# A change to a kernel

A Trainium2 kernel in Tile. Each change is traced through the code before it is run; then its result is given, and at the end why.

## The inputs

From the reference program:

~~~python
D_MODEL = 1024
BATCH = 1
SEQ = 256
DEPTH = 1
SSD_EXPAND = 2
SSD_D_INNER = SSD_EXPAND * D_MODEL
SSD_HEAD_DIM = 64
SSD_HEADS = SSD_D_INNER // SSD_HEAD_DIM
SSD_GROUPS = 4
SSD_HEADS_PER_GROUP = SSD_HEADS // SSD_GROUPS
SSD_STATE = 128
SSD_CONV = 4
SSD_CHUNK = 128
SSD_CONV_CH = SSD_D_INNER + 2 * SSD_GROUPS * SSD_STATE
SSD_DT_MIN = 0.001
SSD_DT_MAX = 0.1
DA_HEAD_DIM = 64
DA_HEADS = D_MODEL // (2 * DA_HEAD_DIM)
DA_V_DIM = 2 * DA_HEAD_DIM
DA_WIDTH = DA_HEADS * 2 * DA_HEAD_DIM
Q_BLOCK = 128
N_BRANCH = 2
D_FF = 2816
EPS = 1e-6
IN_SIZES = [SSD_D_INNER, SSD_CONV_CH, SSD_HEADS, DA_WIDTH, DA_WIDTH, DA_WIDTH, N_BRANCH * D_MODEL]
D_IN_PROJ = sum(IN_SIZES)
IN_SPLITS = np.cumsum(IN_SIZES)[:-1].tolist()
kernel_name = "hybrid_ssd_diffattn_macaron_block"
~~~

The reference program's inputs, by name, type and shape:

~~~text
x: float32 [1, 256, 1024]
ffn1_pre_g: float32 [1, 1024]
ffn1_w_gate: float32 [1, 1024, 2816]
ffn1_w_up: float32 [1, 1024, 2816]
ffn1_w_down: float32 [1, 2816, 1024]
ffn1_post_g: float32 [1, 1024]
mix_pre_g: float32 [1, 1024]
w_in: float32 [1, 1024, 10272]
gate_b: float32 [1, 2048]
ssd_conv_w: float32 [1, 4, 3072]
ssd_conv_b: float32 [1, 3072]
ssd_dt_bias: float32 [1, 32]
ssd_A_log: float32 [1, 32]
ssd_D: float32 [1, 32]
ssd_norm_g: float32 [1, 2048]
ssd_w_branch: float32 [1, 2048, 1024]
da_lambda_q1: float32 [1, 64]
da_lambda_k1: float32 [1, 64]
da_lambda_q2: float32 [1, 64]
da_lambda_k2: float32 [1, 64]
da_subln_g: float32 [1, 128]
da_w_branch: float32 [1, 1024, 1024]
w_out: float32 [1, 1024, 1024]
mix_post_g: float32 [1, 1024]
ffn2_pre_g: float32 [1, 1024]
ffn2_w_gate: float32 [1, 1024, 2816]
ffn2_w_up: float32 [1, 1024, 2816]
ffn2_w_down: float32 [1, 2816, 1024]
ffn2_post_g: float32 [1, 1024]
~~~

## The kernel

This version passes the check below. Parts that the changes do not touch are left out, as marked.

~~~python
from contextlib import ExitStack
import concourse.bass as bass
import concourse.tile as tile
from concourse import mybir
from concourse._compat import with_exitstack
F32 = mybir.dt.float32
F32R = mybir.dt.float32r
AF = mybir.ActivationFunctionType
ALU = mybir.AluOpType
AX = mybir.AxisListType
SILU = "silu_and_others"
EXP_LN = "natural_log_exp_and_others"
SIGMOID = "sigmoid_and_others"
P = 128
T = 256
D = 1024
FF = 2816
KD = D // P
EPS = 1e-6
H_SSD = 32
H_ATT = 8
NEG = -1e30
K4_BUFS = 29
K3_BUFS = 4
K2_BUFS = 7
RAW_BUFS = 3
H_PAD, ACS_PAD = 32, 0
AHEAD = 3
WARM = 6
FILL = 2
TAIL = 3
BG_US = 3.15
# ... lines 33 to 39 stand in the diff
@with_exitstack
def tile_hybrid_layer(ctx: ExitStack, tc: tile.TileContext, x, ffn1_pre_g, ffn1_w_gate, ffn1_w_up,
                      ffn1_w_down, ffn1_post_g, mix_pre_g, w_in, gate_b, ssd_conv_w, ssd_conv_b,
                      ssd_dt_bias, ssd_A_log, ssd_D, ssd_norm_g, ssd_w_branch, da_lambda_q1,
                      da_lambda_k1, da_lambda_q2, da_lambda_k2, da_subln_g, da_w_branch, w_out,
                      mix_post_g, ffn2_pre_g, ffn2_w_gate, ffn2_w_up, ffn2_w_down, ffn2_post_g, out):
    nc = tc.nc
    const = ctx.enter_context(tc.tile_pool(name="const", bufs=1))
    sb = ctx.enter_context(tc.tile_pool(name="sb", bufs=1))
    ps = ctx.enter_context(tc.tile_pool(name="ps", bufs=1, space=bass.MemoryType.PSUM))
    dram = ctx.enter_context(tc.tile_pool(name="dram", bufs=1, space=bass.MemoryType.DRAM))
    def k4(shape, name, dt=F32):
        return sb.tile(shape, dt, tag="k4", name=name, bufs=K4_BUFS)
    def k3(shape, name, dt=F32):
        return sb.tile(shape, dt, tag="k3", name=name, bufs=K3_BUFS)
    def k2(shape, name, dt=F32):
        return sb.tile(shape, dt, tag="k2", name=name, bufs=K2_BUFS)
    def jk(shape, name):
        return sb.tile(shape, F32, tag="jk", name=name, bufs=2)
    def tiny(n, name):
        return sb.tile([P, n], F32, tag=f"tiny{n}", name=name, bufs=10 if n > 4 else 16)
    def pj(name):
        return ps.tile([P, 512], F32, tag="pj", name=name, bufs=3)
    def pjt(name):
        return pj(name).rearrange("p (m t) -> p m t", m=2)
    def bg(shape, name):
        return ps.tile(shape, F32, tag="bg", name=name, bufs=5)
    class Quad:
        PLAIN = {1: 0, 2: 2, 3: 3}
        SUMS = {5: (1, 0), 6: (3, 5), 7: (3, 1), 4: (2, 6)}
        def __init__(self, i, products, homes=None):
            self.i, self.sums, self.products, self.homes = i, {}, products, homes
            self.uses = [[p for p in products if p in (1, 5)], [p for p in products if p in (5, 7)],
                         [p for p in products if p in (2, 4)], [p for p in products if p in (3, 6, 7)]]
        def quarter(self, n, p):
            self.uses[n].remove(p)
            return raws[self.i + n // 2][:, :, (n % 2) * 512:(n % 2 + 1) * 512]
        def give_back(self):
            for j in range(2):
                if raws[self.i + j] is not None and not self.uses[2 * j] and not self.uses[2 * j + 1]:
                    raws[self.i + j] = None
                    refill()
        def sum_of(self, p):
            if p not in self.sums:
                n, m = self.SUMS[p]
                m = self.sum_of(m) if p in (6, 4) else self.quarter(m, p)
                t = self.homes(p) if self.homes else k4([P, 2, 512], f"wt{self.i}{p}")
                nc.vector.tensor_sub(t, self.quarter(n, p), m)
                self.sums[p] = t
            return self.sums[p]
        def split(self, p):
            load_to(self.i + 2)
            hi = k4([P, 2, 512], f"wqh{self.i}{p}", F32R)
            src = self.quarter(self.PLAIN[p], p) if p in self.PLAIN else self.sum_of(p)
            nc.scalar.copy(hi, src)
            rest = self.products[self.products.index(p) + 1:]
            for later in rest[:1] + tuple(q for q in rest[1:2] if p == 3 and q == 4):
                if later in self.SUMS:
                    self.sum_of(later)
            lo = k4([P, 2, 512], f"wql{self.i}{p}", F32R)
            nc.vector.tensor_sub(lo, src, hi.bitcast(F32))
            self.give_back()
            return lambda kt: hi[:, kt, :], lambda kt: lo[:, kt, :]
    class Stored(Quad):
        def __init__(self, i, products, at):
            self.i, self.products, self.at = i, products, at
            self.uses = [[p for p in products if at[p][0] == n] for n in range(4)]
        def split(self, p):
            n, part = self.at[p]
            load_to(self.i + n + 1)
            src = part(raws[self.i + n])
            hi, lo = (k4([P, 2, 512], f"wq{x_}{self.i}{p}", F32R) for x_ in "hl")
            nc.scalar.copy(hi, src)
            nc.vector.tensor_sub(lo, src, hi.bitcast(F32))
            self.uses[n].remove(p)
            if not self.uses[n]:
                raws[self.i + n] = None
                refill()
            return lambda kt: hi[:, kt, :], lambda kt: lo[:, kt, :]
    chunks, units, homes = [], [], {}
# ... lines 120 to 135 left out
    def stored_quad(w, k0, products, tag):
        n, first = len(units), len(chunks)
        sums = products[1:3] + products[5:] if products[1] == 6 else products[3:]
        store = dram.tile([P, 4, D], F32, name=f"sums_{tag}{k0}")
        at, todo = {}, [1, 2, *sums[::2]] if sums[0] == 5 else [1, sums[0], 2, sums[2]]
        for i, p in enumerate(todo):
# ... lines 142 to 147 left out
            else:
                j = sums.index(p)
                homes[len(chunks)] = tag
                chunk(store[:, j:j + 2, :], [P, 2, D])
                for o in range(2):
                    at[sums[j + o]] = (i, lambda r, o=o: r[:, o, :].rearrange("p (k c) -> p k c", k=2))
# ... lines 154 to 156 left out
        return w, k0, sums, store
    def stored_sums(w, k0, sums, store):
# ... lines 159 to 163 left out
        for p, n, a, b in ((5, 0, 1, 0), (7, 1, 3, 1), (6, 3, 3, 0), (4, 2, 2, 3)):
            nc.vector.tensor_sub(t[n], t[a], t[b])
            nc.gpsimd.dma_start(store[:, sums.index(p), :], t[n].rearrange("p k c -> p (k c)"))
            yield
    down, QUADS, stored = {}, {}, {}
    for tag, plan in DOWN.items():
        QUADS[tag] = [int(c) for c in plan if c.isdigit()]
        rest = [j for j in range(FF // T) if j // 2 not in QUADS[tag]]
        down[tag] = []
        for i, c in enumerate(plan.replace(" ", "")):
            if c in "qQ":
                down[tag].append((c, int(plan.replace(" ", "")[i + 1])))
            elif c == "p":
                down[tag].append(("p", rest.pop(0)))
    w_in2 = w_in[0]
    Z0, XS0, B0, C0, DT0, Q0, KK0, V0, G0 = 0, 2048, 4096, 4608, 5120, 5152, 6176, 7200, 8224
    def ffn_chunks(tag, wg, wu, wd):
# ... lines 181 to 186 left out
        for kind, j in down[tag]:
            products = LAST if j == QUADS[tag][-1] else FIRST
            if kind == "q":
                quad(wd[0], j * 2 * T, products)
            elif kind == "Q":
# ... lines 192 to 194 left out
    ffn_chunks("f1", ffn1_w_gate, ffn1_w_up, ffn1_w_down)
# ... lines 196 to 204 left out
    for c in range(4):
        t_chunk(w_in2, 0, Q0 + c * T)
# ... lines 207 to 226 left out
    ffn_chunks("f2", ffn2_w_gate, ffn2_w_up, ffn2_w_down)
# ... lines 228 to 230 left out
    def behind(m, what):
        if normed[what] is not None:
# ... lines 233 to 235 left out
    def refill():
        while len(raws) < len(chunks):
            at_home = lambda i: (homes.get(i) is None) == (homes.get(len(raws)) is None)
            if sum(r is not None and at_home(i) for i, r in enumerate(raws)) >= (2 if len(raws) in homes else RAW_BUFS):
# ... lines 240 to 243 left out
    def load_to(n, half_way=None):
        while len(raws) < min(n, len(chunks)):
# ... lines 246 to 255 left out
            for j in range(0, shape[1], nj):
                if half_way is not None and j == shape[1] // 2:
# ... lines 258 to 279 left out
    def split_by_hand(i):
# ... lines 281 to 289 left out
        def done():
            raws[i] = None
            load_to(i + 1 + RAW_BUFS)
        return hi, lo, done
    def split_to(n):
        while len(splits) < min(n, len(units)):
            of, p = units[len(splits)]
            if p is not None:
# ... lines 298 to 301 left out
    def ahead_of(i, n):
        n *= 4
        while n > 0 and i < len(units):
            n -= 4 if units[i][1] is None else 1
            i += 1
        return i
    def take(ahead=AHEAD):
# ... lines 309 to 313 left out
        if p is not None:
# ... lines 315 to 321 left out
    def mm_t(acc, w, act, k0=0, first=True, last=True, ks=range(KD)):
        (wh, wl), (ah, al, _) = w, act
        acc = acc if isinstance(acc, list) else [acc[:, m, :] for m in range(2)]
        for m in range(2):
            cs = slice(m * P, (m + 1) * P)
            for j in ks:
                nc.tensor.matmul(acc[m], wh(j)[:, cs], ah(k0 + j), start=first and j == ks[0], stop=False)
                nc.tensor.matmul(acc[m], wh(j)[:, cs], al(k0 + j), start=False, stop=False)
            for j in ks:
                nc.tensor.matmul(acc[m], wl(j)[:, cs], ah(k0 + j), start=False, stop=last and j == ks[-1])
    def mm_part(acc, w, act, m, part, first):
        (wh, wl), (ah, _, ahl) = w, act
        to, w_, x_ = (acc, wh, ahl) if part == "hi" else (acc[:, :T], wl, ah)
        for j in range(KD):
            nc.tensor.matmul(to, w_(j)[:, m * P:(m + 1) * P], x_(j), start=first and j == 0,
                             stop=not first and j == KD - 1, skip_group_check=True)
    def taken_from(acc, dst, scale=None):
        if scale is None:
# ... lines 340 to 358 left out
    def mm_nat(acc, w, act, k0, first, last, late):
        (wh, wl), (ah, al) = w, act
        pairs = [(ah, wh), (al, wh), (ah, wl)] if late == "w" else [(ah, wh), (ah, wl), (al, wh)]
        terms = [(p, j) for j in range(4) for p in pairs[:2]] if late == "w" else \
            [(p, j) for p in pairs[:2] for j in range(4)]
        terms += [(pairs[2], j) for j in range(4)]
        for i, ((a, b), j) in enumerate(terms):
            nc.tensor.matmul(acc, a(k0 + j), b(j), start=first and i == 0, stop=last and i == 11)
    def mm_both(accs, w, acts, k0, first, last, between={}, by_pairs=False):
        wh, wl = w
        of = lambda n, w_, j: [(b, acts[b][n], w_, j) for b in range(2)]
        los = [of(0, wl, j) for j in range(4)]
        if by_pairs:
            terms = []
            for j in (0, 2):
                terms += of(0, wh, j) + of(0, wh, j + 1) + of(1, wh, j) + of(1, wh, j + 1) + los[j] + los[j + 1]
        else:
            his = [[(b, a, wh, j) for b in range(2) for a in acts[b]] for j in range(4)]
            terms = his[0] + his[1] + los[0] + his[2] + los[1] + his[3] + los[2] + los[3]
        for i, (b, x_, w_, j) in enumerate(terms):
            nc.tensor.matmul(accs[b], x_(k0 + j), w_(j), start=first and j == 0 and w_ is wh and x_ is acts[b][0],
                             stop=last and j == 3 and w_ is wl)
# ... lines 381 to 390 left out
    def act(*args, **kw):
        a = nc.scalar.activation(*args, **kw)
        if act_fence[0] is not None:
# ... lines 394 to 447 left out
    for name, v in (("mx", mix_pre_g), ("f2", ffn2_pre_g),
# ... lines 449 to 491 left out
        return lambda j: parts[j // 4][0][:, j % 4, :], lambda j: parts[j // 4][1][:, j % 4, :]
    def square(ss, b, q, tag, eng=None):
        src = h[:, b, halves[q]]
        if eng is nc.vector:
            nc.vector.scalar_tensor_tensor(jk([P, 512], f"sq_{tag}{b}{q}"), src, 1.0 / D, src, ALU.mult,
                                           ALU.mult, accum_out=ss[:, q:q + 1])
        else:
            sum_sq(ss[:, q:q + 1], src, 1.0, f"sq_{tag}{b}{q}")
    def rms(b, tag):
        ss = tiny(2, f"ss_{tag}{b}")
        for q in range(2):
            square(ss, b, q, tag)
        return rstd_of(ss, 1.0, f"r_{tag}{b}")
    def unit(b, q, r, tag, eng):
        un = k2([P, 512], f"un_{tag}{b}{q}")
        last_unit[0] = eng.tensor_scalar(un, h[:, b, halves[q]], r, None, ALU.mult).ins
        return un
    def diag(r, tag):
        dr = k2([P, P], f"dr_{tag}")
        last_pool[0] = nc.gpsimd.tensor_scalar(dr, ident, r, None, ALU.mult).ins
        return dr
    def on_rows(rb, dr, tag):
        nc.tensor.matmul(rb, ones, dr, start=True, stop=True)
        rbs = k2([P, P], f"rbs_{tag}")
        nc.scalar.copy(rbs, rb)
        return rbs
    def rescaled(pus, rbs, g, tag):
        out = []
        for q in range(2):
            us = k2([P, 4, P], f"us_{tag}{q}")
            for i in range(4):
                nc.vector.scalar_tensor_tensor(us[:, i, :], pus[q][:, i, :], g(q * 4 + i), rbs, ALU.mult,
                                               ALU.mult)
            out.append(us)
        return out
    def set_u(b, us):
        for q in range(2):
            split(*in_u(b)(q), us[q])
    def norm_half(n, b, q, acc, pg, fold, tag, cs=slice(0, 512)):
        if "ss" not in n:
            n["ss"] = tiny(2, f"sp_{tag}{b}")
        sum_sq(n["ss"][:, q:q + 1], acc[:, cs], fold, f"jp_{tag}{b}{q}")
        if q == 0 and fold > 1.0:
            n["e"] = tiny(1, f"ep_{tag}{b}")
            nc.vector.tensor_scalar(n["e"], n["ss"][:, 0:1], fold * EPS, None, ALU.add)
        if ("og", q) not in n:
            n["og", q] = k2([P, 512], f"og_{tag}{b}{q}")
        n["mul"] = nc.vector.tensor_tensor(n["og", q][:, cs], acc[:, cs], pg[:, halves[q]][:, cs], ALU.mult).ins
    def norm_quarters(n, b, q, acc, pg, fold, tag, parts, tail):
        ss, e = tiny(1, f"sq_{tag}{b}"), tiny(1, f"eq_{tag}{b}")
        og = n["og", q] = k2([P, 512], f"og_{tag}{b}{q}")
        def add(i):
            return nc.vector.tensor_tensor(acc[:, parts[i]], tail[i], acc[:, parts[i]], ALU.add)
        def gain(i):
            return nc.vector.tensor_tensor(og[:, parts[i]], acc[:, parts[i]], pg[:, halves[q]][:, parts[i]], ALU.mult)
        add(0)
        sum_sq(ss, acc[:, parts[0]], fold, f"jq_{tag}{b}{q}")
        act(e, ss, AF.Identity, bias=n["e"])
        n["e"] = e
        first = gain(0)
        tc.add_manual_dep(add(1).ins, first.ins.name, order, reason="the third quarter first")
        last = acc[:, parts[1]]
        nc.vector.scalar_tensor_tensor(jk([P, 512], f"jp_{tag}{b}{q}")[:, :256], last, fold / D, last, ALU.mult,
                                       ALU.mult, accum_out=n["ss"][:, q:q + 1])
        gain(1)
    def rstd_act(ss, e, name):
        r = tiny(1, name)
        act(r, ss[:, 1:2], AF.Ln, bias=e)
        act(r, r, AF.Exp, scale=-0.5)
        return r
    def norm_end(n, b, fold, tag):
        if fold > 1.0:
            r = rstd_act(n["ss"], n["e"], f"rp_{tag}{b}")
            n["exp"] = act_last[0]
        else:
            r = rstd_of(n["ss"], fold, f"rp_{tag}{b}")
        for q in range(2):
            hq = h[:, b, halves[q]]
            n["h"] = nc.vector.scalar_tensor_tensor(hq, n["og", q], r, hq, ALU.mult, ALU.add).ins
    def load_gain(v, name):
# ... lines 572 to 578 stand in the diff
        held = []
        def one(i, w, parts, late=True, others=True, cs=slice(0, 512), to=None):
            wh, wl = w
            for kt in range(2):
                ah, al = acts[2 * pairs[i] + kt]
                for b, qs in parts:
                    ts = slice(b * P, (b + 1) * P)
                    for x_, w_ in ((ah, wh), (al, wh), (ah, wl)):
                        if not (late if kt == 1 and w_ is wl else others):
                            continue
                        for q in qs:
# ... lines 590 to 596 stand in the diff
                    begun()
        for i in range(n):
            w = take(min(n - i, AHEAD))
            if i < n - TAIL:
                one(i, w, ((0, (0, 1)), (1, (0, 1))))
            else:
                held.append((i, w))
        taken_all()
        own_order(PE)
        for q in range(2):
            for i, w in held:
                one(i, w, ((0, (q,)),), late=not norms or q == 1 or i < n - 1)
                if norms and q == 1 and i == n - TAIL:
                    one(*held[-1], ((0, (0,)),), others=False)
                    half(0, 0)
                    normed["lo"] = norms[0]["mul"]
            if not norms or q == 1:
                half(0, q)
        ready(0)
        split_to(ahead_of(taken[0], AHEAD - 2))
        if norms:
            normed["lo"] = norms[0]["h"]
        split_to(ahead_of(taken[0], AHEAD - 1))
        for q in range(2):
            for i, w in held:
                if q == 1 and i == n - TAIL + (1 if norms else 0):
                    turned()
                if quarters and q == 1 and i == n - 1:
                    for cs, to in zip(quarters, tail):
                        one(i, w, ((1, (q,)),), cs=cs, to=to)
                else:
                    one(i, w, ((1, (q,)),))
            half(1, q)
        if not norms:
            split_to(ahead_of(taken[0], AHEAD))
        ready(1)
        if norms:
            if len(splits) < len(units):
                steps = split_steps()
                normed["lo"] = norms[1]["mul"]
                next(steps)
                normed.update(lo=norms[1]["h"], cast=norms[1]["exp"])
                for _ in steps:
                    pass
            normed.update(unit_done)
    def sums_of(g, even, odd):
        bs = (slice(0, P), slice(P, T))
        v = k4([P, 4, 2, P], f"sv{g}")
        full = g in (0, 3)
        hi, lo = ((k4 if full else k3)([P, 4 if full else 3, 2, P], f"s{n}{g}", F32R) for n in "hl")
        more = None if full else k2([P, 2, 2, P], f"s4{g}", F32R)
        nc.vector.tensor_tensor(v[:, 0], even[:, :, bs[1]], odd[:, :, bs[1]], ALU.add)
        nc.vector.tensor_sub(v[:, 2], even[:, :, bs[0]], even[:, :, bs[1]])
        nc.vector.tensor_sub(v[:, 1], v[:, 0], even[:, :, bs[0]])
        nc.vector.tensor_sub(v[:, 3], odd[:, :, bs[0]], v[:, 1])
        if full:
            split(hi, lo, v)
            return tuple([x_[:, i] for i in range(4)] for x_ in (hi, lo))
        split(hi, lo, v[:, 0:3])
        split(more[:, 0], more[:, 1], v[:, 3])
        return ([hi[:, i] for i in range(3)] + [more[:, 0]], [lo[:, i] for i in range(3)] + [more[:, 1]])
    def of_piece(p, kt, acts, sh, sl):
        if p in (1, 2, 4):
            k, b = {1: (0, 0), 2: (2, 0), 4: (2, 1)}[p]
            return [x_[:, b * P:(b + 1) * P] for x_ in acts[k + kt]]
        return [x_[{5: 0, 6: 1, 7: 2, 3: 3}[p]][:, kt, :] for x_ in (sh, sl)]
    def mm_mixed(acts, sums, turn_next, half, done, turned):
        at = {1: "a", 6: "a", 7: "a", 4: "a", 2: "b", 5: "d", 3: "d"}
        banks = {"a": pj("acc_mxa")}
        begun = set()
        sh, sl = sums
        p1, u2, p5, c4 = (k2([P, 512], f"{n}_mx") for n in ("p1", "u2", "p5", "c4"))
        def mm(o, x_, w_, stop):
            nc.tensor.matmul(banks[o], x_, w_, start=o not in begun, stop=stop, skip_group_check=True)
            begun.add(o)
        def piece(p, w):
            o, (wh, wl) = at[p], w
            if o not in banks:
                banks[o] = bg([P, 512], f"acc_mx{o}")
            for kt in range(2):
                ah, al = of_piece(p, kt, acts[:4], sh, sl)
                for x_, w_ in ((ah, wh), (al, wh), (ah, wl)):
                    mm(o, x_, w_(kt), kt == 1 and w_ is wl and p in (1, 5, 6, 7))
        def plain(b, q, i):
            o, (wh, wl) = (("b", "d"), ("a", "e"))[b][q], ws[i]
            for kt in range(2):
                ah, al = (x_[:, b * P:(b + 1) * P] for x_ in acts[4 + 2 * i + kt])
                for x_, w_ in ((ah, wh), (al, wh), (ah, wl)):
                    mm(o, x_, w_(kt)[:, halves[q]], i == 1 and kt == 1 and w_ is wl)
        split_to(taken[0] + 8)
        piece(1, take(0))
        nc.scalar.copy(p1, banks["a"])
        piece(2, take(0))
        piece(6, take(0))
        nc.scalar.copy(u2, banks["a"])
        turn_next()
        split_to(taken[0] + 6)
        piece(5, take(0))
        nc.scalar.copy(p5, banks["d"])
        turn_next()
        w3, w7 = take(0), take(0)
        ws = [take(0) for _ in range(2)]
        w4 = take(0)
        plain(0, 0, 0)
        piece(3, w3)
        split_to(taken[0] + 1)
        steps = split_steps()
        next(steps)
        plain(0, 1, 0)
        plain(0, 0, 1)
        half(0, 0, banks["b"], p1)
        plain(0, 1, 1)
        half(0, 1, banks["d"], u2)
        normed["lo"] = done(0)
        for _ in steps:
            pass
        piece(7, w7)
        nc.vector.tensor_tensor(c4, banks["a"], p5, ALU.add)
        banks["e"] = pj("acc_mxe")
        plain(1, 1, 0)
        plain(1, 1, 1)
        half(1, 1, banks["e"], c4)
        turned()
        piece(4, w4)
        for i in range(2):
            plain(1, 0, i)
        half(1, 0, banks["a"], None)
        normed["lo"] = done(1)
    def mm_quads(acts, sums, tag):
        bank = {p: bg([P, 512], f"acc_{tag}p{p}") for p in (2, 3, 5, 4, 8)}
        bank.update({p: pj(f"acc_{tag}p{p}") for p in (1, 6, 7)})
        acc = [[bank[2], bank[3]], [bank[4], bank[8]]]
        begun, n_quads = set(), max(n for n, (kind, j) in enumerate(down[tag]) if kind in "qQ") + 1
        opened.add(tag)
        refill()
        of_quads = down[tag][:n_quads]
        def mm(p, x_, w_, last):
            nc.tensor.matmul(bank[p], x_, w_, start=p not in begun, stop=last and p in (1, 5, 6, 7))
            begun.add(p)
        for n, (kind, j) in enumerate(of_quads):
            last = n == n_quads - 1
            if kind == "p":
                wh, wl = take()
                for kt in range(2):
                    ah, al = acts[2 * j + kt]
                    for b in range(2):
                        ts = slice(b * P, (b + 1) * P)
                        for x_, w_ in ((ah, wh), (al, wh), (ah, wl)):
                            for q in range(2):
                                p = ((2, 3), (4, 8))[b][q]
                                mm(p, x_[:, ts], w_(kt)[:, halves[q]], False)
                continue
            sh, sl = sums[j]
            for p in LAST if last else FIRST:
                wh, wl = take()
                for kt in range(2):
                    ah, al = of_piece(p, kt, acts[4 * j:4 * j + 4], sh, sl)
                    for x_, w_ in ((ah, wh), (al, wh), (ah, wl)):
                        mm(p, x_, w_(kt), last and kt == 1 and w_ is wl)
            sums[j] = None
        p1, u2, u3, u4, c4 = (k2([P, 512], f"{n}_{tag}") for n in ("p1", "u2", "u3", "u4", "c4"))
        add = lambda o, a, b: nc.vector.tensor_tensor(o, a, b, ALU.add)
        def combine():
            nc.scalar.copy(p1, bank[1])
            m = add(u2, bank[6], p1)
            tc.add_manual_dep(m.ins, last_wlo[0].name, order, reason="behind the last chunk's weights")
# ... lines 763 to 769 stand in the diff
            new_u(tag)
            self.to0 = in_u(0)
            self.left, self.r0 = [], None
        def block0(self):
            for q in range(2):
                self.turn0(q)
            if self.r0 is None:
                self.r0 = rms(0, self.tag)
        def turn0(self, q):
            self.pus.append(turn(0, q, h[:, 0, halves[q]], self.g, self.to0, self.tag))
        def unit1(self, scalar):
            if scalar:
                ss, e = tiny(2, f"ss_{self.tag}1"), tiny(1, f"e_{self.tag}1")
                square(ss, 1, 0, self.tag)
                nc.scalar.activation(e, ss[:, 0:1], AF.Identity, bias=eps_c)
                square(ss, 1, 1, self.tag)
                r = rstd_act(ss, e, f"r_{self.tag}1")
                unit_done["cast"] = act_last[0]
            else:
                r = rms(1, self.tag)
            self.un = [unit(1, q, r, self.tag, nc.vector) for q in range(2)]
            unit_done["lo"] = last_unit[0]
        def turn1(self, q):
            turn(1, q, self.un[q], self.g, in_u(1), self.tag)
        def products(self, evict, at):
            ws = [take(1) for _ in range(4)]
            normed.update(lo=None, cast=None)
            n = 0
            for b in range(2):
                act = of_block(self.to0 if b == 0 else in_u(1))
                for i in range(2):
                    acc = pj(f"pn_{self.tag}{b}{i}")
                    for c in range(2):
                        mm_nat(acc, ws[2 * i + c], act, c * 4, c == 0, c == 1, "u")
                        n += 1
                        for f in at.get(n, ()):
                            f()
                    if b == 1:
                        evict(b, i, acc, None)
                    else:
                        self.left.append(lambda i=i, acc=acc: evict(0, i, acc, self.r0))
            free_order()
        def turns1(self):
            for q in range(2):
                self.turn1(q)
        def settle(self):
            for f in self.left:
                f()
            self.left.clear()
        def rescale(self):
            rbs = on_rows(bg([P, P], f"rb_{self.tag}"), diag(self.r0, self.tag), self.tag)
            set_u(0, rescaled(self.pus, rbs, self.g, self.tag))
    ov = out[0].rearrange("(b p) d -> p b d", p=P)
    def store(b):
        for q, eng in enumerate((nc.sync, nc.scalar)):
            eng.dma_start(ov[:, b, halves[q]], h[:, b, halves[q]])
    def ffn(post_v, tag, ready, turned, then, products):
        gu = []
        gh = k4([P, 4, T], f"gh_{tag}0", F32R)
        gl = k4([P, 4, T], f"gl_{tag}0", F32R)
        gu += [(gh[:, m, :], gl[:, m, :]) for m in range(4)]
        sgs = []
        def evict(b, i, acc, r):
            if i == 0:
                sgs.append(k2([P, 512], f"sg_{tag}b{b}"))
                act(sgs[b], acc, AF.Silu, scale=1.0 if r is None else r)
            elif r is None:
                nc.vector.tensor_tensor(sgs[b], acc, sgs[b], ALU.mult)
            else:
                nc.vector.scalar_tensor_tensor(sgs[b], acc, r, sgs[b], ALU.mult, ALU.mult)
        def back(b):
            bs = slice(b * P, (b + 1) * P)
            pt_ = bg([P, 4, P], f"pt_{tag}{b}")
            for m in range(4):
                nc.tensor.transpose(pt_[:, m, :], sgs[b][:, m * P:(m + 1) * P], ident)
            if 0 in QUADS[tag]:
                nc.scalar.copy(first[0][:, :, bs], pt_)
            split(gh[:, :, bs], gl[:, :, bs], pt_)
        first = [k4([P, 4, T], f"g0_{tag}")] if 0 in QUADS[tag] else []
        products(evict, back)
        back(1)
        del sgs
        then()
        sums = {}
        ahead = [step for job in stored.get(tag, ()) for step in (job, None, None, None, None)]
        under_way = []
        def store_sums(n):
            for _ in range(n):
                job = ahead.pop(0)
                if job is not None:
                    under_way[:] = [stored_sums(*job)]
                next(under_way[0])
        for j in range(2, FF // T):
            if j % 2 == 0:
                gh = k4([P, 4, T], f"gh_{tag}{j}", F32R)
                gl = k4([P, 4, T], f"gl_{tag}{j}", F32R)
            o = (j % 2) * 2
            gu += [(gh[:, o + m, :], gl[:, o + m, :]) for m in range(2)]
            sg = k2([P, 2, T], f"sg_{tag}{j}")
            mm_runs(sg, f"pg_{tag}{j}", take(), act_u, 0)
            act(sg, sg, AF.Silu)
            if stored.get(tag):
                store_sums({4: 1, 6: 1, 8: 1}.get(j, 0))
            su = k2([P, 2, T], f"su_{tag}{j}")
            mm_runs(su, f"pup_{tag}{j}", take(), act_u, 1)
            nc.vector.tensor_tensor(sg, su, sg, ALU.mult)
            split(gh[:, o:o + 2, :], gl[:, o:o + 2, :], sg)
            if j // 2 in QUADS[tag]:
                if j % 2:
                    sums[j // 2] = sums_of(j // 2, even, sg)
                else:
                    even = sg
            if first:
                sums[0] = sums_of(0, first[0][:, :2, :], first[0][:, 2:, :])
                del first[0]
# ... lines 885 to 891 stand in the diff
        tail = [pj(f"tail{i}")[:, :256] for i in range(len(quarters))]
        def half(b, q):
            parts = quarters if b == 1 and q == 1 and quarters else (slice(0, 512),)
            r = rest[b][q]
            for cs in parts:
                behind(nc.vector.tensor_tensor(r[:, cs], acc[b][q][:, cs], r[:, cs], ALU.add), "lo")
            if len(parts) > 1:
                norm_quarters(norms[b], b, q, r, pg, 4.0, tag, parts, tail)
            else:
                norm_half(norms[b], b, q, r, pg, 4.0, tag)
# ... lines 902 to 908 stand in the diff
    gain_f = lambda j: cols_f[:, j:j + 1]
    pus = [None] * 4
    ss_all = tiny(4, "ss_f")
    ss_f = [ss_all[:, 2 * b:2 * b + 2] for b in range(2)]
    def raised(n):
        pus[n] = pu = bg([P, 2, 2, P], f"pu_f1{n}")
        for i in range(2):
            for b in range(2):
                nc.tensor.transpose(pu[:, i, b, :], h[:, b, (2 * n + i) * P:(2 * n + i + 1) * P], ident)
    def raw_hi(n):
        for i in range(2):
            nc.scalar.activation(raw_u[n][:, i, 0], pus[n][:, i], AF.Identity, scale=gain_f(2 * n + i))
    def raw_lo(n):
        for i in range(2):
            nc.vector.scalar_tensor_tensor(raw_u[n][:, i, 1], pus[n][:, i], gain_f(2 * n + i),
                                           raw_u[n][:, i, 0].bitcast(F32), ALU.mult, ALU.subtract)
    raised(0)
    warm(FILL)
    hi0, lo0, done0 = split_by_hand(0)
    hi0(nc.vector.tensor_copy, 0)
    raw_hi(0)
    hi0(nc.vector.tensor_copy, 1)
    raw_lo(0)
    square(ss_f[0], 0, 0, "f1")
    lo0(0)
    lo0(1)
    def first_products(evict, back):
        acts = [tuple(lambda k, b=b, n=n: raw_u[k // 2][:, k % 2, n, b, :] for n in range(2)) for b in range(2)]
        acc = [[pj(f"pn_f1{b}0") for b in range(2)], None]
        r_all, dr = tiny(2, "r_f1"), []
        r = [r_all[:, b:b + 1] for b in range(2)]
        hi1, lo1, done1 = split_by_hand(1)
        def second():
            raised(1)
            hi0(nc.vector.tensor_copy, 2)
            raw_hi(1)
            hi0(nc.vector.tensor_copy, 3)
            raw_lo(1)
            lo0(2)
            lo0(3)
            done0()
            square(ss_f[1], 1, 0, "f1")
            square(ss_f[1], 1, 1, "f1")
            square(ss_f[0], 0, 1, "f1", nc.vector)
            for b in (1, 0):
                nc.gpsimd.tensor_scalar(r[b], ss_f[b][:, 0:1], ss_f[b][:, 1:2], EPS, ALU.add, ALU.add)
            last_pool[0] = nc.gpsimd.tensor_tensor(r_all, r_all, nhalves, ALU.pow).ins
        def third():
            raised(2)
            raw_hi(2)
            hi1(nc.scalar.copy, 0, 2)
            raw_lo(2)
        def fourth():
            raised(3)
            lo1(0, 2)
            raw_hi(3)
            raw_lo(3)
            hi1(nc.scalar.copy, 2, 2)
            for b in range(2):
                dr.append(k2([P, P], f"dr_f1{b}"))
                nc.scalar.activation(dr[b], ident, AF.Identity, scale=r[b])
            lo1(2, 2)
            done1()
        mm_both(acc[0], take(1), acts, 0, True, False, {4: second, 16: third, 20: fourth}, True)
        rbs = k2([P, 2, P], "rbs_f1")
        us = [k4([P, 4, T], f"us_f1{q}") for q in range(2)]
        ws = []
        def rescaled_by(n):
            for i in range(2):
                o = us[n // 2][:, n % 2 * 2 + i, :].rearrange("p (b t) -> p b t", b=2)
                nc.vector.scalar_tensor_tensor(o, pus[n][:, i], gain_f(2 * n + i), rbs, ALU.mult, ALU.mult)
        def rows():
            rb = bg([P, 2, P], "rb_f1")
            for b in range(2):
                nc.tensor.matmul(rb[:, b, :], ones, dr[b], start=True, stop=True)
            nc.scalar.copy(rbs, rb)
            rescaled_by(0)
            ws.append(take(1))
            for n in range(1, 4):
                rescaled_by(n)
        mm_both(acc[0], take(1), acts, 4, False, True, {12: rows}, True)
        acc[1] = [pj("pn_f101"), bg([P, 512], "pn_f111")]
        for b in range(2):
            evict(b, 0, acc[0][b], r[b])
        mm_both(acc[1], ws[0], acts, 0, True, False)
# ... lines 994 to 996 left out
        mm_both(acc[1], w, acts, 4, False, True)
# ... lines 998 to 1011 left out
    def next_norm(tag, name, early=False):
        g = lambda j: cols_a[:, col[name] + j:col[name] + j + 1]
        made = []
        def ready(b):
# ... lines 1016 to 1021 left out
        return made, ready, lambda: made[0].block0()
    made, ready, turned = next_norm("mx", "mx")
    ffn(ffn1_post_g, "f1", ready, turned, gains, first_products)
# ... lines 1025 to 1061 left out
    def evict_v(b, c, acc, r):
        if r is None:
# ... lines 1064 to 1072 left out
    for jj in range(2):
        for a in (uh, ul):
            for i in range(4):
                k = i * 2 + jj
                nc.tensor.matmul(pdt[i * H_SSD:(i + 1) * H_SSD, :], wdt[:, k, :], a(k).bitcast(F32),
                                 start=jj == 0 and a is uh, stop=jj == 1 and a is ul)
# ... lines 1079 to 1142 left out
        acc = k2([P, 2, T], f"bc{i}")
# ... lines 1144 to 1161 left out
    def ssd_work(groups):
        for g in groups:
# ... lines 1164 to 1193 left out
            for c in (3, 2, 1, 0):
                for keys in range(2):
                    for i in range(2):
# ... lines 1197 to 1200 left out
                        if last is not None:
# ... lines 1202 to 1208 left out
    def ssd_norm(groups):
# ... lines 1210 to 1238 left out
        while todo or under_way:
            if todo and len(under_way) < 2:
                under_way.append(todo.pop(0))
            for w in list(under_way):
                us = next(w, None)
                if us is None:
# ... lines 1245 to 1252 left out
    class Head:
# ... lines 1254 to 1279 left out
        def combine(self):
# ... lines 1281 to 1339 left out
    def att_work():
        pairs = [Pair(hp) for hp in range(H_ATT // 2)]
        heads = [Head(hd, pairs[hd // 2]) for hd in range(H_ATT)]
        for n in range(H_ATT // 2 + 2):
# ... lines 1344 to 1351 left out
            if n == 3:
                pairs[0].turn()
# ... lines 1354 to 1356 left out
            for head in here:
                head.combine()
                yield 1.3
            yield BREAK
            if old:
                for head in old:
                    head.values()
                pairs[n - 1].norm()
                if n == 4:
                    pairs[2].turn()
# ... lines 1367 to 1369 left out
            if n in (3, 5):
                pairs[n - 2].turn()
                yield 0.8
    class Background:
# ... lines 1374 to 1377 left out
        def run(self, us):
            self.due += us
            while self.due > 0 and self.q:
                step = next(self.q[0], STOP)
                if step is STOP:
                    self.q.pop(0)
                elif step is BREAK:
# ... lines 1385 to 1456 left out
    while yl[3] is None:
# ... lines 1458 to 1467 left out
    def turn_merged(n):
        for q, b, t in merges[:n]:
            if len(turned_halves) == q:
                turned_halves.append([k4([P, 4, T], f"m{x_}{q}", F32R) for x_ in "hl"])
# ... lines 1472 to 1477 left out
            if q == 0:
                for i, x_ in enumerate(plain_mg):
                    nc.scalar.copy(x_[:, :, bs], pt[:, 2 * i:2 * i + 2, :])
# ... lines 1481 to 1503 left out
    made, ready, turned = next_norm("f2", "f2", True)
    norms_mx = [{}, {}]
    def half_mixed(b, q, acc, rest):
        if rest is not None:
            nc.vector.tensor_tensor(rest, acc, rest, ALU.add)
            acc = rest
        norm_half(norms_mx[b], b, q, acc, pg, 1.0, "mxp")
    def mixed(b):
        norm_end(norms_mx[b], b, 1.0, "mxp")
        ready(b)
        return norms_mx[b]["h"]
    mm_mixed(mg, sums_mg[0], lambda: turn_merged(1), half_mixed, mixed, turned)
    norm = made[0]
    ffn(ffn2_post_g, "f2", store, lambda: None, lambda: None, lambda evict, back: norm.products(
# ... lines 1518 to 1525 left out
def kernel(**inputs):
# ... lines 1527 to 1533 left out
    for name in _INS:
        a = _np.ascontiguousarray(inputs[name])
        arrays[f"in_{name}_dram"] = a
        args.append(nc.dram_tensor(f"in_{name}_dram", a.shape, _mybir.dt.from_np(a.dtype), kind="ExternalInput").ap())
    for i, (shape, dtype) in enumerate(_OUTS):
        dt = _mybir.dt.from_np(_np.dtype(dtype))
        args.append(nc.dram_tensor(f"out_{i}_dram", shape, dt, kind="ExternalOutput").ap())
# ... lines 1541 to 1545 left out
~~~

## The check

Each version is built for the chip and then run in the instruction-level simulator with its race detector on. The run must end, and the outputs must be finite and agree with the reference within bounds. A version can fail by a data race, a semaphore race, a deadlock, NaN or inf, wrong values, a read of memory that it has not written, or a refusal by the build. The simulator fills memory that was never written with NaN and refuses most reads of bytes that still belong to an earlier tile. Tile gives a tile its slot at its first write; tiles of one tag take their slots in the order in which the code first writes them, while other ready work may be reordered; a deadlock over slots is found when the kernel is built.

## Change 1, to the kernel above

~~~diff
--- before.py
+++ after.py
@@ -33,7 +33,7 @@
 QK_US = 2.4
 GATE_US = 1.75
 SSD_US = 1.55
-DOWN = {"f1": "q1 p q2 p q3 ppp", "f2": "q1 p q2 p q3 ppp"}
+DOWN = {"f1": "q1 p q2 p q3 ppp", "f2": "q1 Q2 q3 Q0 ppp"}
 FIRST, LAST = (1, 2, 3, 5, 7, 6, 4), (1, 6, 7, 2, 3, 5, 4)
 MIXED = (1, 2, 6, 5, 3, 7, 4)
 BREAK, STOP = object(), object()
@@ -572,7 +572,7 @@
         pg = k4([P, D], name)
         nc.gpsimd.dma_start(pg, v[0].partition_broadcast(P))
         return pg
-    def mm_n(acc, acts, ready, turned, begun=lambda: None, pairs=None, begin=True, taken_all=lambda: None, norms=None,
+    def mm_n(acc, acts, ready, turned, begun=lambda: None, pairs=None, begin=(), taken_all=lambda: None, norms=None,
              half=lambda b, q: None, quarters=(), tail=None):
         pairs = pairs or range(len(acts) // 2)
         n = len(pairs)
@@ -590,7 +590,7 @@
                             nc.tensor.matmul(acc[b][q][:, cs] if to is None else to, x_[:, ts],
                                              w_(kt)[:, halves[q]][:, cs],
                                              start=to is not None and kt == 0 and x_ is ah and w_ is wh or
-                                             begin and i == 0 and kt == 0 and x_ is ah and w_ is wh,
+                                             (b, q) in begin and i == 0 and kt == 0 and x_ is ah and w_ is wh,
                                              stop=i == (n - 2 if quarters and b and q and to is None else n - 1)
                                              and kt == 1 and w_ is wl)
                 if i == 0:
@@ -763,7 +763,8 @@
             add(u3, bank[7], u2)
             add(u4, bank[5], u2)
             add(c4, bank[5], u3)
-        return acc, [[p1, u4], [u3, c4]], combine, [j for kind, j in down[tag][n_quads:]]
+        return acc, [[p1, u4], [u3, c4]], combine, [j for kind, j in down[tag][n_quads:]], \
+            [(b, q) for b in range(2) for q in range(2) if ((2, 3), (4, 8))[b][q] not in begun]
     class Norm:
         def __init__(self, tag, g):
             self.tag, self.g, self.pus = tag, g, []
@@ -885,7 +886,7 @@
             if stored.get(tag):
                 store_sums({2: 1, 4: 2, 5: 0, 6: 3, 8: 1}.get(j, 0))
         act_table(EXP_LN)
-        acc, rest, combine, pairs = mm_quads(gu, sums, tag)
+        acc, rest, combine, pairs, begin = mm_quads(gu, sums, tag)
         pg = load_gain(post_v, f"pg_{tag}")
         norms = [{}, {}]
         quarters = (slice(0, 256), slice(256, 512)) if tag == "f2" else ()
@@ -902,7 +903,7 @@
         def done(b):
             norm_end(norms[b], b, 4.0, tag)
             ready(b)
-        mm_n(acc, gu, done, turned, pairs=pairs, begin=False,
+        mm_n(acc, gu, done, turned, pairs=pairs, begin=begin,
              taken_all=combine, norms=norms, half=half, quarters=quarters, tail=tail)
     new_u("f1")
     raw_u = [k4([P, 2, 2, 2, P], f"raw_u{n}", F32R) for n in range(4)]
~~~

### Trace

1. The hunks, in order.
   - `DOWN["f2"]` goes from `q1 p q2 p q3 ppp` to `q1 Q2 q3 Q0 ppp`. It touches the chunk and unit lists, the DRAM `store` tiles, the k4 tag and the PSUM banks of `mm_quads`.
   - `mm_n` changes its default `begin` from `True` to `()`.
   - The start flag in `one` becomes `(b, q) in begin and i == 0 ...`.
   - `mm_quads` returns a fifth item, the (b, q) whose bank is not in `begun`.
   - `ffn` unpacks five items.
   - `ffn` passes `begin=begin`.

2. Parsing the plan. The string without spaces is `q1Q2q3Q0ppp`, so `QUADS["f2"] = [1, 2, 3, 0]`. `rest` keeps j with j // 2 outside {0,1,2,3}: 8, 9, 10. The list becomes (q,1), (Q,2), (q,3), (Q,0), (p,8), (p,9), (p,10). Four quads cover 16 pieces of 128 rows and three plain pairs cover 6, in all 22 = 2816 / 128. No row is lost or doubled.

3. Product order. `ffn_chunks` uses `LAST` where `j == QUADS[tag][-1]`, that is j = 0. `mm_quads` uses `LAST` at n = 3, also j = 0. For Q2, `FIRST` gives sums (5,7,6,4) and todo [1,2,5,6]. For Q0, `LAST` has `products[1] == 6`, so sums = (6,7)+(5,4) and todo = [1,6,2,5]. The stored pairs are then (6,7) and (5,4), consumed as 1,6,7,2,3,5,4. Product 3 comes from the omitted branch.

4. Do the stored sums equal those of `Quad`? In `SUMS`, p5 = q1 - q0, p7 = q3 - q1, p6 = q3 - p5, p4 = q2 - p6. `stored_sums` runs t0 = t1 - t0, t1 = t3 - t1, t3 = t3 - t0 (p5 by then), t2 = t2 - t3 (p6 by then). The four agree, and no operand is overwritten before its last use.

5. Are both jobs finished? `ahead` holds two jobs of five steps, 10 in all. The calls inside the loop give j=2: 0+1, j=4: 1+2, j=5: 0, j=6: 1+3, j=8: 1+1. That is 1+3+4+2 = 10. The generator shows four yields in its loop; a fifth must be in the omitted lines 159 to 163, which cannot be read. With it, both stores are fully written in code order at j = 8, before `opened.add(tag)` in `mm_quads`. The count closes on the printed schedule.

6. Could a stored chunk be loaded before its bytes are written? `Stored.split` calls `load_to(self.i + n + 1)`. Before `mm_quads`, the last `take()` of j = 10 splits eight product units ahead: all seven of q1's and Q2's product 1. Q2's other units come after these. Its stored pairs come after its products 1, 2 and 3, so their split is emitted inside `mm_quads`. The gate in `refill` is in the omitted lines 240 to 243. The DRAM tile is a Tile tile, so the write by `nc.gpsimd.dma_start` and the later read are a tracked dependency. The Trainium skill's DMA page says that same-queue order does not order a DMA behind the one whose bytes it reads and that the completion semaphore does; such a wait is what a tracked dependency yields.

7. Do the two DRAM tiles share a tag? The pool has `bufs=1`, and both come from one line, with names `sums_f2{k0}` that differ through k0 (1024 and 0). No tag is passed. If the tag followed the Python variable, they would share one. If the tag follows the explicit name, there are two tags. The printed lines do not decide this; the distinct name makes the second reading the likelier.

8. Quad 0's activations. `0 in QUADS[tag]` makes `first = [k4(... "g0_f2")]` before `products(evict, back)`. `back` writes each `bs` half from `pt_`, a ScalarE read of PSUM into SBUF, which is legal. `sums[0] = sums_of(0, first[0][:, :2, :], first[0][:, 2:, :])` runs at j = 2, after both halves, provided that the omitted caller runs `back(0)`; gh and gl need that call anyway. Shapes are [P,2,256] each, cut at 128 as `sums_of` wants. `full` is true for g = 0, so hi and lo are k4 tiles, written by `split`.

9. k4 slots, 29, counted live in code order.
   - At j = 8: gh/gl pairs through j = 8 10, sums[0] 2, weights in use plus two ahead 12: 24. Four more for `t`, if those are k4, give 28.
   k3 still carries only groups 1 and 2, four tiles in four slots.

10. PSUM in `mm_quads`. Banks 2, 3, 5, 4 are started by quads. Bank 8 was written only by plain pairs, and none now stands before n = 4, so `begun` lacks 8. The returned list is exactly [(1, 1)]. For f1, j = 0 and 1 are plain inside the quads, 8 is begun and the list is empty, the same as the old `False`.

11. Bank 8 in `mm_n`. n = 3 and TAIL = 3, so every pair is held. For b = 1, q = 1, i = 0, kt = 0, the first term `ah, wh` starts the bank over all 512 columns. `ah` and `al` are distinct tuple members, so the flag fires once. Pair 1 accumulates and stops at `n - 2`; pair 2 goes to the `tail` banks with their own starts. The skill's PSUM page says the first matmul of a group must clear the bits; this one does. Banks 2, 3 and 4 get no second start, so their quad products survive.

12. The other bg tiles. Bank 8 is the fifth of five bg slots and is first written last; no later bg tile waits on it. The three pj tiles are read by `combine` before the `tail` tiles and before `half`. The changed default of `begin` has no other printed caller.

13. Forecast. The riskiest new access is the first accumulation into bank 8, closed by `(b, q) in begin` holding (1, 1). The store schedule closes at 10 steps. What remains possible is a slot deadlock, through the thin k4 margin; no printed line shows it. A pass is expected.

Verdict before the run: it passes the check (chance of passing: 71 in 100).

### Result

The version passed the check.

## Why change 1 passed

A near version read memory that it had not written, or went out of bounds:

~~~text
RuntimeError: Attempt to read data for psum tensor acc_f2p8_6747 (id: 251) accessed memory that's potentially conflicting with
  - pup_f2101_6702 (line 66, id: 246)
~~~

From that version to this one:

~~~diff
--- before.py
+++ after.py
@@ -573,5 +573,5 @@
         nc.gpsimd.dma_start(pg, v[0].partition_broadcast(P))
         return pg
-    def mm_n(acc, acts, ready, turned, begun=lambda: None, pairs=None, begin=True, taken_all=lambda: None, norms=None,
+    def mm_n(acc, acts, ready, turned, begun=lambda: None, pairs=None, begin=(), taken_all=lambda: None, norms=None,
              half=lambda b, q: None, quarters=(), tail=None):
         pairs = pairs or range(len(acts) // 2)
@@ -591,5 +591,5 @@
                                              w_(kt)[:, halves[q]][:, cs],
                                              start=to is not None and kt == 0 and x_ is ah and w_ is wh or
-                                             begin and i == 0 and kt == 0 and x_ is ah and w_ is wh,
+                                             (b, q) in begin and i == 0 and kt == 0 and x_ is ah and w_ is wh,
                                              stop=i == (n - 2 if quarters and b and q and to is None else n - 1)
                                              and kt == 1 and w_ is wl)
@@ -764,5 +764,6 @@
             add(u4, bank[5], u2)
             add(c4, bank[5], u3)
-        return acc, [[p1, u4], [u3, c4]], combine, [j for kind, j in down[tag][n_quads:]]
+        return acc, [[p1, u4], [u3, c4]], combine, [j for kind, j in down[tag][n_quads:]], \
+            [(b, q) for b in range(2) for q in range(2) if ((2, 3), (4, 8))[b][q] not in begun]
     class Norm:
         def __init__(self, tag, g):
@@ -886,5 +887,5 @@
                 store_sums({2: 1, 4: 2, 5: 0, 6: 3, 8: 1}.get(j, 0))
         act_table(EXP_LN)
-        acc, rest, combine, pairs = mm_quads(gu, sums, tag)
+        acc, rest, combine, pairs, begin = mm_quads(gu, sums, tag)
         pg = load_gain(post_v, f"pg_{tag}")
         norms = [{}, {}]
@@ -903,5 +904,5 @@
             norm_end(norms[b], b, 4.0, tag)
             ready(b)
-        mm_n(acc, gu, done, turned, pairs=pairs, begin=False,
+        mm_n(acc, gu, done, turned, pairs=pairs, begin=begin,
              taken_all=combine, norms=norms, half=half, quarters=quarters, tail=tail)
     new_u("f1")
~~~

With `q1 Q2 q3 Q0 ppp` no plain pair stands among the quads, and quad products use banks 1 to 7 only. `mm_quads` therefore never writes `bank[8]`, the (1, 1) accumulator. Its first matmul comes in `mm_n`.

The returned list, `if ((2, 3), (4, 8))[b][q] not in begun`, is then [(1, 1)]. `(b, q) in begin and i == 0` starts that bank once, over all 512 columns. Banks 2, 3 and 4 are absent from the list, so their quad sums are not restarted.

The near version passed `begin=False`, and for the full-width matmuls no other term gives a start. Bank 8 thus only accumulated. Its message names `acc_f2p8` against `pup_f2101`, likely the earlier holder of the same bg slot: an accumulating matmul read bytes that still belonged to that tile.

In the version before the change, plain pairs 0 and 1 stood between the quads, and the first began bank 8 inside `mm_quads`. That made `begin=False` sound.

The rule that a group's first matmul must set the clearing flag comes from the Trainium skill's PSUM page. The refusal comes from the checker. By that page, a chip would add onto stale data wherever the written bits were still set (not run).

The trace in hindsight. The forecast was right. Steps 10 and 11 decided it: only bank 8 is unbegun, and it gets one start.

Step 9 is false at j = 8: "sums[0] 2". Group 3's sums are made at j = 7 and are also k4 (`full = g in (0, 3)`), so the term is 4. Its "24" becomes 26, and its "28" with four `t` tiles becomes 30, above 29. The pass shows that those premises overcount or that the lifetimes differ; the omitted lines hold the tag of `t`.

Step 5's fifth yield and step 7's DRAM tags rested on left-out lines or a guess. The result settles the first, along with the k4 deadlock doubt. Step 6 left the `refill` gate unseen.

To carry over. When a plan change moves the only work that first writes a PSUM bank, list for each accumulation group which matmul now comes first and check that it alone of the group carries `start`.
